# A change to a kernel

A Trainium2 kernel in raw Bass. Each change is traced through the code before it is run; then its result is given, and at the end why.

## The inputs

From the reference program:

~~~python
D_MODEL = 1024
BATCH = 1
SEQ = 512
DEPTH = 2
DEC_BATCH = 1
DEC_SEQ = 32
PAST_LEN = 256
CHUNK = 64
Q_BLOCK = 128
N_HEADS = 8
HEAD_DIM = 64
V_DIM = 2 * HEAD_DIM
ATTN_QK = N_HEADS * HEAD_DIM
ATTN_V = N_HEADS * V_DIM
D_LRU = D_MODEL
LRU_BLOCKS = 16
LRU_BW = D_LRU // LRU_BLOCKS
CONV_W = 4
LRU_C = 8.0
D_FF = 4 * D_MODEL
EPS = 1e-6
NEG = -1e30
IN_SIZES = (ATTN_QK, ATTN_QK, ATTN_QK, ATTN_QK, ATTN_V, D_LRU, D_LRU, D_MODEL, D_MODEL)
D_IN = 4 * ATTN_QK + ATTN_V + 2 * D_LRU + 2 * D_MODEL
kernel_name = "hybrid_diffattn_rglru_streaming_step"
_drawn_inputs = setup_inputs
def setup_inputs(seed: int = 0) -> dict:
    key = jax.random.key(seed)
    ks = jax.random.split(key, 32)
    f32 = jnp.float32
    nrm = lambda k, s, sc: jax.random.normal(k, s, f32) * sc
    gain = lambda k, s: 1.0 + 0.05 * jax.random.normal(k, s, f32)
    u = jax.random.uniform(ks[20], (DEPTH, D_LRU), f32, 0.9, 0.999)
    a_base = u ** (1.0 / LRU_C)
    lru_lambda = jnp.log(a_base) - jnp.log1p(-a_base)
    return {
        'x_prompt': nrm(ks[0], (BATCH, SEQ, D_MODEL), 1.0),
        'x_sample': nrm(ks[1], (DEC_BATCH, DEC_SEQ, D_MODEL), 1.0),
        'cache_k': nrm(ks[2], (DEPTH, DEC_BATCH, PAST_LEN, 2 * N_HEADS, HEAD_DIM), 1.0),
        'cache_v': nrm(ks[3], (DEPTH, DEC_BATCH, PAST_LEN, N_HEADS, V_DIM), 1.0),
        'state_conv': nrm(ks[4], (DEPTH, DEC_BATCH, CONV_W - 1, D_LRU), 1.0),
        'state_lru': nrm(ks[5], (DEPTH, DEC_BATCH, D_LRU), 0.5),
        'w_in': nrm(ks[6], (DEPTH, D_MODEL, D_IN), D_MODEL ** -0.5),
        'lambda_q1': nrm(ks[7], (DEPTH, HEAD_DIM), 0.1),
        'lambda_k1': nrm(ks[8], (DEPTH, HEAD_DIM), 0.1),
        'lambda_q2': nrm(ks[9], (DEPTH, HEAD_DIM), 0.1),
        'lambda_k2': nrm(ks[10], (DEPTH, HEAD_DIM), 0.1),
        'g_sub': gain(ks[11], (DEPTH, V_DIM)),
        'conv_w': nrm(ks[12], (DEPTH, CONV_W, D_LRU), CONV_W ** -0.5),
        'conv_b': nrm(ks[13], (DEPTH, D_LRU), 0.01),
        'w_rg': nrm(ks[14], (DEPTH, LRU_BLOCKS, LRU_BW, LRU_BW), LRU_BW ** -0.5),
        'b_rg': nrm(ks[15], (DEPTH, D_LRU), 0.01),
        'w_ig': nrm(ks[16], (DEPTH, LRU_BLOCKS, LRU_BW, LRU_BW), LRU_BW ** -0.5),
        'b_ig': nrm(ks[17], (DEPTH, D_LRU), 0.01),
        'lru_lambda': lru_lambda,
        'w_branch_attn': nrm(ks[18], (DEPTH, ATTN_V, D_MODEL), ATTN_V ** -0.5),
        'w_branch_lru': nrm(ks[19], (DEPTH, D_LRU, D_MODEL), D_LRU ** -0.5),
        'w_out': nrm(ks[21], (DEPTH, D_MODEL, D_MODEL), D_MODEL ** -0.5),
        'w_up': nrm(ks[22], (DEPTH, D_MODEL, D_FF), D_MODEL ** -0.5),
        'w_down': nrm(ks[23], (DEPTH, D_FF, D_MODEL), D_FF ** -0.5),
        'g_mix_pre': gain(ks[24], (DEPTH, D_MODEL)),
        'g_mix_post': gain(ks[25], (DEPTH, D_MODEL)),
        'g_mlp_pre': gain(ks[26], (DEPTH, D_MODEL)),
        'g_mlp_post': gain(ks[27], (DEPTH, D_MODEL)),
    }
def setup_inputs(seed=0):
    import zlib
    import numpy as np
    out = dict(_drawn_inputs(seed))
    spreads = {}
    factors = {'lambda_q2': 3.328, 'b_rg': 29.665, 'b_ig': 8.0}
    for name, (base, spread) in spreads.items():
        noise = np.random.default_rng([zlib.crc32(name.encode()), seed]).standard_normal(out[name].shape)
        drawn = base * np.exp(spread * noise) if base else spread * noise
        out[name] = __import__('jax').numpy.asarray(drawn.astype(out[name].dtype))
    for name, factor in factors.items():
        out[name] = (out[name] * factor).astype(out[name].dtype)
    return out
~~~

## The kernel

This version passes the check below. Parts that the changes do not touch are left out, as marked.

~~~python
import math
from contextlib import ExitStack
import concourse.bass as bass
from concourse import mybir
P = 128
ALU = mybir.AluOpType
ACT = mybir.ActivationFunctionType
F32 = mybir.dt.float32
F32R = mybir.dt.float32r
EPS = 1e-6
NHEAD = 8
HD = 64
# ... lines 13 to 15 left out
KT = 8
NS = 32
NP_ = 512
NT = NS + NP_
HT = NT // 2
PAST = 256
NKS = PAST + NS
# ... lines 23 to 27 left out
TL = 144
# ... lines 29 to 39 left out
def need(eng, sem, value, first=False):
    if first or isinstance(value, int) and value <= 0:
        return
    eng.wait_ge(sem, value)
# ... lines 44 to 54 left out
def hybrid_encoder(nc, A, out):
    DEPTH = A["w_in"].shape[0]
    with ExitStack() as ctx:
        base = (nc.sbuf_base + 31) // 32 * 32
        arena = {}
        def at(name, shape, dt, offset):
            size = 4
            for s in shape[1:]:
                size *= s
            assert offset + size <= nc.sbuf_usable_end, (name, offset + size)
            arena[name] = (offset, size)
            return nc.alloc_sbuf_tensor_at(name, shape, dt, offset=offset)
# ... lines 67 to 77 left out
        def sem(name):
            return ctx.enter_context(nc.semaphore(name))
        TILE = NT * 4
# ... lines 81 to 90 left out
        bias_s = sb("bias_s", [NS, 2, NKS])
# ... lines 92 to 97 left out
        rs_tok = sb("rs_tok", [P, 5])
        mx = sb("mx", [P, 2, 4])
        neg_mx = sb("neg_mx", [P, 2, 4])
        lsum = sb("lsum", [P, 2, 4])
        rl = sb("rl", [P, 2, 4])
        rl2 = sb("rl2", [P, 2, 2])
        rs = sb("rs", [P, NT])
        last = sb("last", [P, 2, 8, KT])
        w_gate = sb("w_gate", [P, 2, 2, P])
        T = sb("T", [P, 2, NT])
        H_AT = room(2 * KT * TILE)
        h_hi = at("h_hi", [P, KT, NT], F32R, H_AT)
        h_lo = at("h_lo", [P, KT, NT], F32R, H_AT + KT * TILE)
        l_hi = at("l_hi", [P, KT, NT], F32R, H_AT)
        m_hi = at("m_hi", [P, KT, NT], F32R, H_AT + KT * TILE)
        BIG = room(4 * KT * TILE)
        O = at("O", [P, KT, NT], F32, BIG)
        o_lo = at("o_lo", [P, KT, NT], F32R, BIG)
        L = at("L", [P, KT, NT], F32, BIG + KT * TILE)
        l_lo = at("l_lo", [P, KT, NT], F32R, BIG + KT * TILE)
        GA = at("GA", [P, KT, NT], F32, BIG + 2 * KT * TILE)
        m_lo = at("m_lo", [P, KT, NT], F32R, BIG + 2 * KT * TILE)
        qk_hi = at("qk_hi", [P, 4, NT], F32R, BIG + 3 * KT * TILE)
        qk_lo = at("qk_lo", [P, 4, NT], F32R, BIG + 3 * KT * TILE + 4 * TILE)
        GB = at("GB", [P, KT, NT], F32, BIG + 3 * KT * TILE)
        u_hi = at("u_hi", [P, 16, NT], F32R, BIG)
        u_lo = at("u_lo", [P, 16, NT], F32R, BIG + 16 * TILE)
        V_AT = room(5 * 256 * 4 * 2 + 8192)
        v_hi = at("v_hi", [P, 5, 2, VD], F32R, V_AT)
        v_lo = at("v_lo", [P, 5, 2, VD], F32R, V_AT + 5120)
        pk_hi = at("pk_hi", [P, 2, PAST], F32R, V_AT + 10240)
        pk_lo = at("pk_lo", [P, 2, PAST], F32R, V_AT + 12288)
        pv_hi = at("pv_hi", [P, 2, 2 * VD], F32R, V_AT + 14336)
# ... lines 131 to 133 left out
        pt_hi = at("pt_hi", [P, 4 * P], F32R, S_AT)
        pt_lo = at("pt_lo", [P, 4 * P], F32R, S_AT + 2048)
        s1 = at("s1", [P, 1600], F32, S_AT + 4096)
        s2 = at("s2", [P, 2, 512], F32, S_AT + 10496)
        stage = at("stage", [P, 2, 5, P], F32, S_AT + 4096)
        sq_o = at("sq_o", [P, NT], F32, S_AT + 9216)
        rr_end = at("rr_end", [P, NT], F32, S_AT + 9216 + TILE)
        R_AT = room(7 * 552 * 4)
        U = at("U", [P, 2, 552], F32, R_AT)
        o_ = R_AT + 2 * 552 * 4
        uc, tr, aa, ti, tm = (at(n, [P, LW], F32, o_ + i * 552 * 4) for i, n in enumerate(["uc", "tr", "aa", "ti", "tm"]))
        pk_raw = at("pk_raw", [P, 2, 2, P], F32, o_ + 3 * 552 * 4)
# ... lines 146 to 151 stand in the diff
        rn = at("rn", [P, NT], F32, R_AT + 4576 + 3 * TILE)
        r2q = at("r2q", [P, NT], F32, R_AT + 4576 + 4 * TILE)
        x_in = at("x_in", [P, 5, KT * P], F32, BIG)
        rows = at("rows", [32, KT * P], F32, BIG + 5 * 4096)
        lq = at("lq", [P, 2, 4, HD], F32, BIG + 6 * 4096)
        lprod = at("lprod", [P, HD], F32, BIG + 7 * 4096)
        lsc = at("lsc", [P, 8, KT * 2], F32, BIG + 7 * 4096 + 256)
        gain_row = at("gain_row", [KT, P], F32, BIG + 7 * 4096 + 1024)
        y_out = at("y_out", [P, 5, 2, 512], F32, BIG)
        last_t = at("last_t", [P, P], F32, BIG + 5 * 4096)
        PJ = ctx.enter_context(nc.psum_tensor("PJ", [P, 2, 2, 512], F32))
        PX = ctx.enter_context(nc.psum_tensor("PX", [P, 4, 512], F32))
        w_landed = [sem(f"w_landed{i}") for i in range(WR + 1)]
        w_hi_ready, w_lo_ready, tile_done, evacuated = map(sem, ("w_hi_ready", "w_lo_ready", "tile_done", "evacuated"))
        x_landed = [sem(f"x_landed{g}") for g in range(5)]
        par_landed, lam_landed, gain_landed, gain_turned, gain_ready = map(sem, ("par_landed", "lam_landed", "gain_landed", "gain_turned", "gain_ready"))
        small_landed, x_in_act, x_in_dve = map(sem, ("small_landed", "x_in_act", "x_in_dve"))
        const_step, ident_ready = sem("const_step"), sem("ident_ready")
# ... lines 170 to 175 stand in the diff
            sem, ("y_squared", "y_summed", "y_ssq", "y_rs", "y_scaled", "x_new"))
# ... lines 177 to 182 stand in the diff
        v_stored = sem("v_stored")
        past_landed, past_turned, pk_hi_ready, pk_lo_ready, pv_hi_ready, pv_lo_ready = map(
            sem, ("past_landed", "past_turned", "pk_hi_ready", "pk_lo_ready", "pv_hi_ready", "pv_lo_ready"))
        bias_ready, scores_done, biased, max_ready, exp_done, norm_step, p_ready = map(
            sem, ("bias_ready", "scores_done", "biased", "max_ready", "exp_done", "norm_step", "p_ready"))
        p_turned, pt_hi_ready, pt_lo_ready, pv_done, o_placed = map(
            sem, ("p_turned", "pt_hi_ready", "pt_lo_ready", "pv_done", "o_placed"))
        o_squared, o_ssq, o_rs, o_normed, o_hi_ready, o_lo_ready = map(
            sem, ("o_squared", "o_ssq", "o_rs", "o_normed", "o_hi_ready", "o_lo_ready"))
        wg_zero, wg_landed, hist_ready, conv_first, conv_step, gates_done, lru_act, lru_step = map(
            sem, ("wg_zero", "wg_landed", "hist_ready", "conv_first", "conv_step", "gates_done", "lru_act", "lru_step"))
        gelu_done, ga_done, gb_done, l_hi_ready, l_lo_ready, b_scaled, m_hi_ready, m_lo_ready = map(
            sem, ("gelu_done", "ga_done", "gb_done", "l_hi_ready", "l_lo_ready", "b_scaled", "m_hi_ready", "m_lo_ready"))
        relu2_done, u_hi_ready, u_lo_ready, f_scaled = map(sem, ("relu2_done", "u_hi_ready", "u_lo_ready", "f_scaled"))
        f_gained, half_trio = sem("f_gained"), sem("half_trio")
        out_turned, last_turned, last_placed, out_stored = map(sem, ("out_turned", "last_turned", "last_placed", "out_stored"))
        out_placed, out_placed_dve = sem("out_placed"), sem("out_placed_dve")
        last_stored = sem("last_stored")
        def own_wait(eng):
            eng.nop(nofuse=True)
        def out_bank(grp, half):
            if grp in (1, 2):
                return PX[:, 2, :] if (grp, half) == (1, 0) else PJ[:, 1, 0, :] if (grp, half) == (1, 1) else PX[:, 3 * half, :]
            if grp == 3:
                return PX[:, 1, :] if half == 0 else PJ[:, 1, 1, :]
            return PJ[:, 0, half, :]
# ... lines 209 to 212 left out
        def mixer_tile(l, first, r, j):
            return TileNo(TL * l + first + 4 * r + j, j, deep=True, apart=2 * l + 1)
        def pair_tile(l, p, i):
            n = TL * l + 12 * p + i
# ... lines 217 to 222 left out
        def gate_b_tile(l, i):
            if i < 2:
                return TileNo(TL * l + T_GB + i, i, apart=2 * l + 1)
            return TileNo(TL * l + T_GB + i, i % WR, deep=True, apart=2 * l + 1)
        def out_tile(l, i):
            return TileNo(TL * l + T_WO + i, i % WR, deep=True, apart=2 * l + 1)
        def mlp_tile(l, c, later, j):
            n = TL * l + (T_MLP + 32 * c) + later + j
            if isinstance(n, int) and n == TL * l + T_MLP:
                return TileNo(n, WR, WR, 0, deep=True, apart=2 * l + 1)
            return TileNo(n, j, deep=True, apart=2 * l + 2)
        def trio_bank(j, h):
            return PJ[:, j, h, 0:HW[h]] if j < 2 else PX[:, 2 + h, 0:HW[h]]
# ... lines 236 to 245 left out
        def cols(g):
            return slice(0, P) if g == 0 else slice(NS + P * (g - 1), NS + P * g)
        def q_shape(qi):
            qs = Q_ORDER[qi]
            return (NS, NKS) if qs == 0 else (P, P * qs)
# ... lines 251 to 257 left out
        def turned_width(t):
            qi, heads = UNITS[t]
            return len(heads) * (3 * NS if Q_ORDER[qi] == 0 else P * Q_ORDER[qi])
        def turned_block(t, i, kt):
            qs = Q_ORDER[UNITS[t][0]]
            w, n = (NS, 3) if qs == 0 else (P, qs)
# ... lines 264 to 268 left out
        def v_sample_at(p):
            return L[0:NS, 2 * p + 1, 0:256]
        def proj(n):
            return PJ[:, n.slot % 2, :, 0:HT]
        def pre_gain(S, k):
            return first_gain[:, k:k + 1] if S == 0 else gain(S // 2, k, R_MPRE if S % 2 else R_GPRE)
        def x_bank(g, b):
            return PX[:, b, :] if g == 4 else PX[:, 2 + b, :] if g == 3 else PJ[:, g - 1, b, :]
# ... lines 277 to 293 left out
        def _(sp):
            def load_x(g):
                if g == 0:
                    sp.dma_start(x_in[0:NS, 0, :], A["x_sample"][0]).then_inc(x_landed[0], 16)
                else:
                    sp.dma_start(x_in[:, g, :], A["x_prompt"][0, P * (g - 1):P * g, :]).then_inc(x_landed[g], 16)
            def load(n, source):
                sp.wait_ge(tile_done, n.value - WR + 1)
                sp.dma_start(raw(n), source).then_inc(w_landed[n.slot], 16)
            def load_early(n, source):
                need(sp, tile_done, n.value - 2 * WR + 1)
# ... lines 305 to 307 left out
            def load_layer(l):
                def pair(p, first=0):
                    for j in range(first, 12):
                        load(TileNo(TL * l + 12 * p + j, j % WR), pair_source(l, p, j))
# ... lines 312 to 314 left out
                for first, name, block in ((T_GB, "w_in", 48), (T_WA, "w_branch_attn", 0), (T_WL, "w_branch_lru", 0), (T_WO, "w_out", 0)):
                    with sp.Fori(0, KT // WR) as r:
                        for j in range(WR):
                            load(TileNo(TL * l + first + WR * r + j, j), columns(name, l, block + WR * r + j))
# ... lines 319 to 347 left out
            for g in range(5):
# ... lines 349 to 351 left out
                sp.dma_start(to, y_out[0:NS if g == 0 else P, g, :, :].rearrange("p a b -> p (a b)")).then_inc(out_stored, 16)
            sp.wait_ge(out_stored, 16 * 5)
        @block.gpsimd
        def _(pool):
# ... lines 356 to 387 left out
                need(pool, pv_lo_ready, g, first=p == 0)
                if p > 0:
                    need(pool, lru_step, 24 * (g - 1), first=p == 1)
                elif l > 0:
                    pool.wait_ge(x_new, x_whole(2 * l))
                else:
                    pool.wait_ge(x_in_dve, 5)
                own_wait(pool)
                for m in range(2):
                    pool.dma_start(pk_raw[:, :, m, :], A["cache_k"][l, 0].rearrange("(a t) (m h) d -> m t a (h d)", t=P, m=2)[m][
                        :, :, P * p:P * p + P]).then_inc(past_landed, 16)
                pool.dma_start(pv_raw[:], A["cache_v"][l, 0].rearrange("(a t) h d -> t a (h d)", t=P)[
                    :, :, 256 * p:256 * p + 256]).then_inc(past_landed, 16)
# ... lines 401 to 406 stand in the diff
                c = 512 * m + P * p
                own_wait(pool)
                pool.dma_start(out["prompt_k"][l, 0].rearrange("(g t) h d -> t g (h d)", t=P)[:, :, c:c + P],
                               stage[:, m, 1:5, :]).then_inc(stored[m], 16)
                pool.dma_start(out["sample_k"][l, 0].rearrange("t h d -> t (h d)")[:, c:c + P], stage[0:NS, m, 0, :]).then_inc(stored[m], 16)
            def store_v(l, p):
                n = TL * l + 12 * p
                pool.wait_ge(evacuated, n + 5)
                own_wait(pool)
                pool.dma_start(out["prompt_v"][l, 0].rearrange("(g t) h d -> t g (h d)", t=P)[:, :, 256 * p:256 * p + 256],
                               v_rows_at(p)).then_inc(v_stored, 16)
                pool.wait_ge(evacuated, n + 6)
                own_wait(pool)
                pool.dma_start(out["sample_v"][l, 0].rearrange("t h d -> t (h d)")[:, 256 * p:256 * p + 256], v_sample_at(p)).then_inc(v_stored, 16)
            for l in range(DEPTH):
                for p in range(4):
                    g = 4 * l + p
                    if p == 0:
                        load_past(l, 0)
                    else:
                        past_lo(g)
                    for i in range(4):
                        pool.wait_ge(qk_hi_ready, 4 * g + i + 1)
# ... lines 430 to 435 stand in the diff
                    if p < 3:
                        load_past(l, p + 1)
                    load_gate_weights(l, p)
                with pool.Fori(0, KT) as i:
                    pool.wait_ge(m_hi_ready, KT * l + i + 1)
                    own_wait(pool)
                    pool.tensor_tensor(m_lo[:, i, :], GB[:, i, :], m_hi[:, i, :].bitcast(F32), ALU.subtract).then_inc(m_lo_ready, 1)
                for c in range(2):
                    with pool.Fori(0, 4) as r:
                        for j in range(4):
                            i = 4 * r + j
                            pool.wait_ge(u_hi_ready, 32 * l + 16 * c + i + 1)
# ... lines 448 to 460 left out
        def _(pe):
# ... lines 462 to 468 left out
            def gemm(n, src, k0, buf, free, first=True, end=True, ks=range(KT), waits=None):
# ... lines 470 to 472 left out
                for k in ks:
# ... lines 474 to 476 left out
                    for a, b in ((0, 0), (0, 1), (1, 0)):
                        for half in range(2):
                            mm = pe.matmul(PJ[:, buf, half, 0:HT], w[a], src[b][:, k0 + k, HT * half:HT * half + HT],
                                           start=first and k == 0 and a + b == 0, stop=end and k == KT - 1 and a == 1)
                if ks[-1] == KT - 1:
                    mm.then_inc(tile_done, 1)
            H = (h_hi, h_lo)
# ... lines 484 to 489 left out
            def half_sum(bank, src, start=True, stop=True):
                return pe.matmul(PX[:, bank, 0:src.shape[-1]], ones[:], src, start=start, stop=stop)
# ... lines 492 to 509 left out
            def turn_par():
# ... lines 511 to 514 left out
                for k in range(KT):
                    mm = pe.transpose(PX[:, 1, 32 * k:32 * k + 32], rows[0:32, P * k:P * k + P], ident[0:32, 0:32])
                mm.then_inc(par_turned, 1)
            def trio(S, tiles):
                l = S // 2
                n, n1, n2 = tiles
                for h in range(2):
                    for k in range(KT):
# ... lines 523 to 528 left out
                        if h == 1 and k == KT - 1:
                            mm.then_inc(tile_done, 1)
# ... lines 531 to 539 left out
                        if k == KT - 1:
                            mm.then_inc(tile_done if h == 1 else half_trio, 1)
# ... lines 542 to 549 left out
                        if h == 1 and k == KT - 1:
                            mm.then_inc(tile_done, 1)
# ... lines 552 to 563 left out
            def fourth(S, n):
# ... lines 565 to 571 left out
                half_gemm(n, H, 0, trio_bank(1, 1), 1, range(KT)).then_inc(tile_done, 1)
            def ones_sum(src, bank=0):
                for half in range(2):
                    mm = pe.matmul(PX[:, bank + half, 0:HT], ones[:], src[:, HT * half:HT * half + HT], start=True, stop=True)
                return mm
            def gates(l, p, u):
# ... lines 578 to 581 left out
                for j in range(2):
                    for half in range(2):
                        mm = pe.matmul(PX[:, 2 * j + half, 0:LH], w_gate[:, u, j, :], uc[:, LH * half:LH * half + LH], start=True, stop=True)
# ... lines 585 to 590 left out
            def turn_k(l, p, m):
                g = 4 * l + p
                n = TileNo(TL * l, 0) + 12 * p + 2 + m
# ... lines 594 to 597 left out
                for grp in range(5):
                    o = PX[:, 1, 0:P] if grp == 0 else PX[:, 0, P * (grp - 1):P * grp]
                    mm = pe.transpose(o, T[:, m % 2, cols(grp)], ident[:])
                mm.then_inc(k_turned, 1)
            def turn_past(l, p):
                g = 4 * l + p
                pe.wait_ge(past_landed, 48 * (g + 1))
                need(pe, pt_lo_ready, NU * g, first=p == 0)
                for m in range(2):
                    for a in range(2):
                        mm = pe.transpose(PX[:, 2, 256 * m + P * a:256 * m + P * a + P], pk_raw[:, a, m, :], ident[:])
                mm.then_inc(past_turned, 1)
            def v_groups(l, p, grps):
                n, n1 = pair_tile(l, p, 4), pair_tile(l, p, 5)
                assert n.hi == 0 or n.hi == 1
                his = w_hi[:, n.hi:3:2 - n.hi, :, :]
                los = w_lo[:, n.slot:n.slot + 2, :, :]
                for grp in grps:
                    if grp == 1:
# ... lines 617 to 627 stand in the diff
                        mm.then_inc(v_bank_done, 1)
                    if grp == 0:
                        mm.then_inc(tile_done, 2)
            def scores(l, p, s):
                g = 4 * l + p
                sg, qs, m = 10 * g + s, Q_ORDER[s // 2], s % 2
                if s == 0:
                    pe.wait_ge(qk_lo_ready, 4 * g + 4)
                    pe.wait_ge(pk_lo_ready, g + 1)
                    pe.wait_ge(k_staged, 2 * g + 2)
                need(pe, biased, 2 * sg, first=p + s == 0)
                QK = (qk_hi, qk_lo)
                PK = (pk_hi, pk_lo)
                R = (slice(0, HD), slice(HD, 2 * HD))
                if qs == 0:
                    for a, b in ((0, 0), (0, 1), (1, 0)):
                        for u in range(2):
                            pe.matmul(PX[:, u, 0:PAST], QK[a][R[u], m, 0:P], PK[b][R[u], m, :], start=a + b == 0, stop=a == 1)
                    for a, b in ((0, 0), (0, 1), (1, 0)):
                        for u in range(2):
                            mm = pe.matmul(PX[:, u, PAST:NKS], QK[a][R[u], m, 0:P], QK[b][R[u], 2 + m, 0:NS], start=a + b == 0, stop=a == 1)
                else:
                    kw = P * qs
                    for a, b in ((0, 0), (0, 1), (1, 0)):
                        for u in range(2):
                            mm = pe.matmul(PX[:, u, 0:kw], QK[a][R[u], m, cols(qs)], QK[b][R[u], 2 + m, NS:NS + kw], start=a + b == 0, stop=a == 1)
                mm.then_inc(scores_done, 1)
            def turn_p(l, p, t):
# ... lines 656 to 664 left out
                for i, u in enumerate(heads):
                    src = s1_at(qi, u)
                    for kt in range(3 if qs == 0 else qs):
                        o = turned_block(t, i, kt)
                        if qs > 0:
                            mm = pe.transpose(PX[:, 2, o], src[:, P * kt:P * kt + P], ident[:])
                        elif kt < 2:
                            mm = pe.transpose(PX[:, 2, o], src[:, P * kt:P * kt + P], ident[0:NS, 0:NS])
                        else:
                            mm = pe.transpose(PX[0:NS, 2, o], src[:, PAST:NKS], ident[0:NS, 0:NS])
                mm.then_inc(p_turned, 1)
            def weigh_v(l, p, t):
# ... lines 677 to 686 left out
                w = NS if qs == 0 else P
                for i, u in enumerate(heads):
                    for kt in kts:
                        o = turned_block(t, i, kt)
                        for a, b in ((0, 0), (0, 1), (1, 0)):
# ... lines 692 to 695 left out
                            else:
                                v, pt = V[a][0:NS, 0, u, :], PT[b][0:NS, o]
                            mm = pe.matmul(PX[:, 3, w * i:w * i + w], v, pt, start=kt == 0 and a + b == 0, stop=kt == kts[-1] and a == 1)
# ... lines 699 to 711 left out
            def down_end(l):
# ... lines 713 to 724 left out
                half_gemm(n, U_, 0, trio_bank(1, 1), 1, range(6, 8), end=False).then_inc(tile_done, 1)
                half_gemm(n1, U_, 8, trio_bank(1, 1), 1, range(KT), first=False).then_inc(tile_done, 1)
            pe.wait_ge(ident_ready, 1)
            pe.wait_ge(x_landed[0], 16)
            for k in range(KT):
                mm = pe.transpose(PX[:, 0, NS * k:NS * k + NS], x_in[0:NS, 0, P * k:P * k + P], ident[0:NS, 0:NS])
# ... lines 731 to 733 left out
            pe.transpose(PX[:, 1, 0:KT], gain_row[:], ident[0:KT, 0:KT]).then_inc(gain_turned, 1)
            turn_x(2)
            for l in range(DEPTH):
                for p in range(4):
                    g = 4 * l + p
                    n, n1, n2, n3 = (pair_tile(l, p, i) for i in range(4))
                    if p == 0:
# ... lines 741 to 743 left out
                        for grp in range(5):
                            mm = pe.matmul(PX[:, 0, 2 * grp:2 * grp + 2], rs[:, cols(grp)], ident[:, 0:2], start=True, stop=True)
# ... lines 746 to 763 left out
                    if p == 0:
                        pe.wait_ge(rs_tok_ready, l + 1)
# ... lines 766 to 817 left out
                half_gemm(n, M, 0, trio_bank(0, 1), 1, range(4, 8)).then_inc(tile_done, 1)
                half_gemm(n1, M, 0, trio_bank(1, 1), 1, range(KT)).then_inc(tile_done, 1)
# ... lines 820 to 835 left out
            pe.transpose(PX[:, 3, 0:P], last[:].rearrange("p l r k -> p (l r k)"), ident[:]).then_inc(last_turned, 1)
            for grp in range(5):
                for half in range(2):
                    pe.wait_ge(x_new, x_count(2 * DEPTH) + 5 * (grp > 2) + 3 + 2 * half)
                    if grp == 2 and half == 1:
                        pe.wait_ge(last_placed, 1)
                    if grp == 3 and half == 0:
                        pe.wait_ge(y_rs, 4 * 2 * DEPTH)
                    if grp == 4:
                        pe.wait_ge(out_placed, half + 1)
                    for k in range(4):
                        mm = pe.transpose(out_bank(grp, half)[:, P * k:P * k + P], X[:, 4 * half + k, cols(grp)], ident[:])
                    mm.then_inc(out_turned, 1)
        @block.scalar
        def _(act):
            def split_hi(n, first=False):
                act.wait_ge(w_landed[n.slot], n.landed())
                need(act, tile_done, n.held, first=first)
# ... lines 854 to 856 left out
            def h_chunk(S, h, c):
# ... lines 858 to 863 left out
                for k in CHUNKS[c]:
                    act.activation(h_hi[:, k, HC[h]], X[:, k, HC[h]], ACT.Copy, scale=pre_gain(S, k)).then_inc(h_hi_ready, 1)
# ... lines 866 to 868 left out
            def half_log(dst, ssq, value, done, h):
                act.wait_ge(ssq, value)
                act.activation(dst[:, HC[h]], PX[:, h, 0:HW[h]], ACT.Ln, scale=1.0 / (KT * P), bias=eps_col[:, 0:1]).then_inc(done, 1)
# ... lines 872 to 889 left out
            def mix_out(l, i, h=None):
# ... lines 891 to 893 left out
                else:
                    act.wait_ge(tile_done, n.value + 1)
# ... lines 896 to 947 left out
            def qk_split(l, p, i):
                g = 4 * l + p
                act.wait_ge(evacuated, TL * l + 12 * p + i + 1)
                act.activation(qk_hi[:, i, :], T[:, i % 2, :], ACT.Copy).then_inc(qk_hi_ready, 1)
            def stage_k(l, p, m):
# ... lines 953 to 957 left out
                act.activation(stage[0:NS, m, 0, :], PX[0:NS, 1, 0:P], ACT.Copy)
                act.activation(stage[:, m, 1:5, :], PX[:, 0, :].rearrange("p (g c) -> p g c", c=P), ACT.Copy).then_inc(k_staged, 1)
            def v_split(l, p):
                n = TL * l + 12 * p
# ... lines 962 to 964 left out
                act.activation(v_hi[0:NS, 0, :, :].rearrange("p u c -> p (u c)"), v_sample_at(p), ACT.Copy).then_inc(v_hi_ready, 1)
            def past_split(l, p):
                g = 4 * l + p
                act.wait_ge(past_turned, g + 1)
                act.activation(pk_hi[:], PX[:, 2, :].rearrange("p (m c) -> p m c", m=2), ACT.Copy).then_inc(pk_hi_ready, 1)
# ... lines 970 to 978 left out
            def p_split(l, p, t):
# ... lines 980 to 983 left out
                act.activation(pt_hi[:, 0:w], PX[:, 2, 0:w], ACT.Copy).then_inc(pt_hi_ready, 1)
            def place_o(l, p, t):
                qi, heads = UNITS[t]
                act.wait_ge(pv_done, NU * (4 * l + p) + t + 1)
                c = cols(Q_ORDER[qi]) if Q_ORDER[qi] else slice(0, NS)
                w = c.stop - c.start
                act.activation(O[:, 2 * p + heads[0]:2 * p + heads[-1] + 1, c],
                               PX[:, 3, 0:w * len(heads)].rearrange("p (u c) -> p u c", u=len(heads)), ACT.Copy).then_inc(o_placed, 1)
            def gelu(l, p, u):
                act.wait_ge(evacuated, TL * l + 12 * p + 8 + u + 1)
                act.wait_ge(v_stored, 32 * (4 * l + p + 1))
                act.activation(L[:, 2 * p + u, :], T[:, u, :], ACT.Gelu_apprx_tanh).then_inc(gelu_done, 1)
            def gate_a(l, p, u):
                act.wait_ge(evacuated, TL * l + 12 * p + 10 + u + 1)
                act.activation(GA[:, 2 * p + u, :], T[:, u, :], ACT.Tanh, scale=0.5).then_inc(ga_done, 1)
            def conv_start(l, p, u):
                g2 = 2 * (4 * l + p) + u
                f = 2 * p + u
                act.wait_ge(evacuated, TL * l + 12 * p + 6 + u + 1)
                need(act, lru_step, 12 * g2 if u == 0 else 12 * g2 - 9, first=p + u == 0)
                act.activation(uc[:], U[:, u, 0:LW], ACT.Identity, scale=gain(l, f, R_CW), bias=gain(l, f, R_CB)).then_inc(conv_first, 1)
            def gate_acts(l, p, u):
# ... lines 1006 to 1010 left out
                for j, t in enumerate((tr, ti)):
                    act.activation(t[:].rearrange("p (a b) -> p a b", a=2), PX[:, 2 * j:2 * j + 2, 0:LH], ACT.Tanh, scale=0.5,
# ... lines 1013 to 1026 left out
            def sub_log(l, p, u):
# ... lines 1028 to 1030 left out
                act.activation(halves(rr(p)), PX[:, 2:4, 0:HT], ACT.Ln, scale=1.0 / VD, bias=eps_col[:, 0:1]).then_inc(o_rs, 1)
# ... lines 1032 to 1108 left out
            for l in range(DEPTH):
# ... lines 1110 to 1194 left out
                with act.Fori(0, KT // 4) as r:
                    for j in range(4):
                        n, i = mixer_tile(l, T_WA, r, j), 4 * r + j
                        split_hi(n + 2)
                        if j == 0:
                            act.wait_ge(tile_done, TL * l + T_WA)
# ... lines 1201 to 1222 left out
                for c in range(2):
# ... lines 1224 to 1226 left out
                    if c == 0:
                        down_four(l, c, 0)
                        act.wait_ge(x_ssq, 3 * l + 3)
                        act.activation(halves(r2q[:]), PX[:, 0:2, 0:HT], ACT.Ln, scale=1.0 / (KT * P), bias=eps_col[:, 0:1]).then_inc(x_rs, 1)
# ... lines 1231 to 1245 left out
            act.activation(last_t[:], PX[:, 3, 0:P], ACT.Copy).then_inc(last_placed, 1)
            for grp in range(5):
                nr = NS if grp == 0 else P
                for half in range(2 if grp < 3 else 1):
                    act.wait_ge(out_turned, 2 * grp + half + 1)
                    act.activation(y_out[0:nr, grp, half, :], out_bank(grp, half)[0:nr, :], ACT.Copy).then_inc(out_placed, 1)
        @block.vector
        def _(dve):
# ... lines 1254 to 1256 left out
            def h_rest(S, h, c):
                for k in CHUNKS[c]:
                    dve.wait_ge(h_hi_ready, 16 * S + 8 * h + k + 1)
                    dve.scalar_tensor_tensor(out=h_lo[:, k, HC[h]], in0=X[:, k, HC[h]], scalar=pre_gain(S, k),
                                             in1=h_hi[:, k, HC[h]].bitcast(F32), op0=ALU.mult, op1=ALU.subtract).then_inc(h_lo_ready, 1)
            def x_sum(l, k):
                if k > 0:
# ... lines 1264 to 1266 left out
                    dve.tensor_tensor(acc_x[:], acc_x[:], sq[:, k % 2, :], ALU.add).then_inc(x_summed, 1)
            def y_sum(l, s, t, c=slice(0, NT)):
# ... lines 1269 to 1271 left out
                dve.tensor_tensor(acc_y[:, c], acc_y[:, c], sq[:, t % 2, c], ALU.add).then_inc(y_summed, 1)
            def x_chunk(l, s, h, c):
# ... lines 1274 to 1283 left out
                dve.tensor_tensor(X[:, kk, HC[h]], X[:, kk, HC[h]], Y[:, kk, HC[h]], ALU.add).then_inc(x_new, 1)
# ... lines 1285 to 1314 left out
            def first_two_out(S):
# ... lines 1316 to 1330 left out
                for j in range(2):
                    dve.wait_ge(tile_done, n.value + j + 1)
# ... lines 1333 to 1336 left out
            def f_last(l, h):
# ... lines 1338 to 1340 left out
                else:
                    dve.wait_ge(tile_done, n.value + 1)
                i = dve.tensor_tensor(Y[:, 7, HC[h]], Y[:, 7, HC[h]], trio_bank(1, h), ALU.add)
# ... lines 1344 to 1350 left out
            def times_rs(dst, n):
                dve.wait_ge(tile_done, n.value + 1)
                dve.tensor_tensor(halves(dst), proj(n), halves(rs[:]), ALU.mult).then_inc(evacuated, 1)
            def qk_tile(l, p, i):
# ... lines 1355 to 1360 left out
                if p > 0:
                    times_rs(T[:, i % 2, :], n)
                else:
                    dve.wait_ge(tile_done, n.value + 1)
                    dve.tensor_tensor(T[:, i % 2, HC[0]], trio_bank(2 if i == 2 else 1, 0), rs[:, HC[0]], ALU.mult)
                    dve.tensor_tensor(T[:, i % 2, HC[1]], trio_bank(2 if i == 2 else 1, 1), rs[:, HC[1]], ALU.mult).then_inc(evacuated, 1)
            def v_rows(l, p, bank):
                g = 4 * l + p
                if bank < 2:
                    dve.wait_ge(v_bank_done, 2 * g + bank + 1)
                    for grp in (2 * bank, 2 * bank + 1):
                        i = dve.tensor_scalar(v_rows_at(p)[:, grp, :], PJ[:, 0, bank, 256 * (grp % 2):256 * (grp % 2) + 256],
# ... lines 1373 to 1379 stand in the diff
                g = 4 * l + p
                dve.wait_ge(v_hi_ready, 2 * g + 1)
                dve.tensor_tensor(v_lo[:, 1:5, :, :].rearrange("p g u c -> p g (u c)"), v_rows_at(p),
                                  v_hi[:, 1:5, :, :].rearrange("p g u c -> p g (u c)").bitcast(F32), ALU.subtract).then_inc(v_lo_ready, 1)
                dve.wait_ge(v_hi_ready, 2 * g + 2)
                dve.tensor_tensor(v_lo[0:NS, 0, :, :].rearrange("p u c -> p (u c)"), v_sample_at(p),
                                  v_hi[0:NS, 0, :, :].rearrange("p u c -> p (u c)").bitcast(F32), ALU.subtract).then_inc(v_lo_ready, 1)
            def u_tile(l, p, u):
                g2 = 2 * (4 * l + p) + u
                n = TileNo(TL * l, 0) + (12 * p + 6 + u)
                f = 2 * p + u
                dve.tensor_copy(U[:, u, 0:3], par[:, f, 16 * l + R_SC:16 * l + R_SC + 3])
                dve.memset(U[:, u, PR:PR + 3], 0.0)
                dve.memset(U[:, u, 550:552], 0.0)
                dve.wait_ge(tile_done, n.value + 1)
                dve.tensor_tensor(U[:, u, 3:3 + NS], PJ[:, n.slot % 2, 0, 0:NS], rs[:, 0:NS], ALU.mult)
                dve.tensor_tensor(U[:, u, 38:38 + HT - NS], PJ[:, n.slot % 2, 0, NS:HT], rs[:, NS:HT], ALU.mult)
                dve.tensor_tensor(U[:, u, 38 + HT - NS:38 + NP_], PJ[:, n.slot % 2, 1, 0:HT], rs[:, HT:NT], ALU.mult).then_inc(evacuated, 1)
            def gated_tile(l, p, i):
# ... lines 1399 to 1404 left out
                times_rs(T[:, i % 2, :], TileNo(TL * l, 0) + (12 * p + 8 + i))
# ... lines 1406 to 1416 left out
            def bias_max(l, p, s):
# ... lines 1418 to 1432 left out
                for u in range(2):
                    if (qi, m) == (2, 0):
                        dve.wait_ge(p_turned, NU * g + u + 1)
                    dve.tensor_tensor_reduce(out=s1_at(qi, u) if m == 0 else s2_at(qi, u), in0=PX[0:nr, u, 0:w],
                                             in1=bias_s[:, u, :] if nr == NS else bias_p[:, u, NP_ - w:NP_],
                                             scale=1.0, scalar=-3.0e38, op0=ALU.add, op1=ALU.max,
# ... lines 1439 to 1441 left out
            def combine(l, p, qi):
# ... lines 1443 to 1451 left out
                for u in range(2):
                    dve.wait_ge(norm_step, n + 3 + u)
                    dve.scalar_tensor_tensor(out=s1_at(qi, u), in0=s2_at(qi, u), scalar=rl2[0:nr, b, u:u + 1], in1=s1_at(qi, u),
                                             op0=ALU.mult, op1=ALU.add).then_inc(p_ready, 1)
            def p_split(l, p, t):
# ... lines 1457 to 1459 left out
                dve.tensor_tensor(pt_lo[:, 0:w], PX[:, 2, 0:w], pt_hi[:, 0:w].bitcast(F32), ALU.subtract).then_inc(pt_lo_ready, 1)
            def past_lo(l, p):
                dve.wait_ge(pk_hi_ready, 4 * l + p + 1)
                dve.tensor_tensor(pk_lo[:], PX[:, 2, :].rearrange("p (m c) -> p m c", m=2), pk_hi[:].bitcast(F32), ALU.subtract).then_inc(pk_lo_ready, 1)
            def conv(l, p, u):
                g2, f = 2 * (4 * l + p) + u, 2 * p + u
                dve.wait_ge(conv_first, g2 + 1)
                for j in range(1, CW):
                    if j > 1:
                        dve.wait_ge(conv_step, 3 * g2 + j - 1)
                    dve.scalar_tensor_tensor(out=uc[:], in0=U[:, u, j:j + LW], scalar=gain(l, f, R_CW + j), in1=uc[:],
                                             op0=ALU.mult, op1=ALU.add).then_inc(conv_step, 1)
            def lru_a(l, p, u):
# ... lines 1473 to 1478 left out
                dve.scalar_tensor_tensor(out=tm[:], in0=tm[:], scalar=1.0, in1=tr[:], op0=ALU.add, op1=ALU.mult).then_inc(lru_step, 1)
                dve.scalar_tensor_tensor(out=ti[:], in0=ti[:], scalar=1.0, in1=uc[:], op0=ALU.add, op1=ALU.mult).then_inc(lru_step, 1)
            def lru_b(l, p, u):
# ... lines 1482 to 1486 left out
                dve.tensor_tensor_scan(tm[:, 0:NS], aa[:, 0:NS], ti[:, 0:NS], gain(l, f, R_SL), ALU.mult, ALU.add).then_inc(lru_step, 1)
                dve.tensor_tensor_scan(tm[:, PR:PR + NP_], aa[:, PR:PR + NP_], ti[:, PR:PR + NP_], 0.0, ALU.mult, ALU.add).then_inc(lru_step, 1)
                dve.wait_ge(gelu_done, g2 + 1)
                dve.wait_ge(lru_step, 12 * g2 + 6)
                dve.tensor_tensor(L[:, f, 0:NS], L[:, f, 0:NS], tm[:, 0:NS], ALU.mult).then_inc(lru_step, 1)
                dve.tensor_tensor(L[:, f, NS:NT], L[:, f, NS:NT], tm[:, PR:PR + NP_], ALU.mult).then_inc(lru_step, 1)
                dve.tensor_copy(last[:, l, 0:3, f], U[:, u, 547:550]).then_inc(lru_step, 1)
                dve.tensor_copy(last[:, l, 3:6, f], U[:, u, NS:NS + 3]).then_inc(lru_step, 1)
                dve.tensor_copy(last[:, l, 6:7, f], tm[:, PR + NP_ - 1:PR + NP_]).then_inc(lru_step, 1)
                dve.tensor_copy(last[:, l, 7:8, f], tm[:, NS - 1:NS]).then_inc(lru_step, 1)
# ... lines 1497 to 1501 left out
            def up_four(l, c, r):
                first = isinstance(r, int) and c == 0
                for j in range(4):
# ... lines 1505 to 1507 left out
                    if not (first and j < 2):
                        dve.wait_ge(u_lo_ready, 16 * (2 * l + c) + 4 * r + j - 1)
                        dve.wait_ge(tile_done, n.value + 1)
# ... lines 1511 to 1520 left out
            def f_tile(l, m):
                n = mlp_tile(l, 1, 16 + 2 * m - 2 * (m % 2), 2 * (m % 2))
                dve.wait_ge(tile_done, n.value + 2)
                for half in range(2):
                    cl = slice(HT * half, HT * half + HT)
                    dve.tensor_tensor(Y[:, m, cl], Y[:, m, cl], PJ[:, m % 2, half, 0:HT], ALU.add).then_inc(evacuated, 1)
# ... lines 1527 to 1530 left out
            def down_four(l, c, r):
                for j in range(2):
# ... lines 1533 to 1535 left out
                    if c == 0:
                        dve.wait_ge(tile_done, n.value + 2)
                        for half in range(2):
# ... lines 1539 to 1541 left out
                            dve.tensor_copy(Y[:, m, cl], PJ[:, j, half, 0:HT]).then_inc(evacuated, 1)
# ... lines 1543 to 1570 left out
            def place_x(g):
                if g == 0:
                    dve.wait_ge(x_turned, 1)
                    dve.tensor_copy(X[:, :, 0:NS], PX[:, 0, 0:256].rearrange("p (k c) -> p k c", k=KT)).then_inc(x_in_dve, 1)
# ... lines 1575 to 1580 left out
            dve.tensor_copy(first_gain[:], PX[:, 1, 0:KT]).then_inc(gain_ready, 1)
# ... lines 1582 to 1597 left out
            dve.tensor_copy(par[:], PX[:, 1, 0:256].rearrange("p (k r) -> p k r", r=32)).then_inc(par_step, 1)
# ... lines 1599 to 1618 left out
            for l in range(DEPTH):
                for j in range(2):
                    i = dve.tensor_tensor_reduce(out=lprod[:], in0=lq[:, l, 2 * j, :], in1=lq[:, l, 2 * j + 1, :], scale=1.0, scalar=0.0,
                                                 op0=ALU.mult, op1=ALU.add, accum_out=lsc[:, 6, 2 * l + j:2 * l + j + 1])
# ... lines 1623 to 1630 left out
            link(dve.tensor_scalar(lsc[:, 3, :], lsc[:, 1, :], 2.0, None, ALU.add))
# ... lines 1632 to 1636 left out
            for t in range(terms - 2, 0, -1):
                link(dve.scalar_tensor_tensor(out=lsc[:, 5, :], in0=lsc[:, 5, :], scalar=1.0 / (2 * t + 1), in1=lsc[:, 4, :],
                                              op0=ALU.add, op1=ALU.mult))
            link(dve.scalar_tensor_tensor(out=lsc[:, 5, :], in0=lsc[:, 5, :], scalar=1.0, in1=lsc[:, 3, :], op0=ALU.add, op1=ALU.mult))
            link(dve.scalar_tensor_tensor(out=lsc[:, 5, :], in0=lsc[:, 5, :], scalar=2.0, in1=lsc[:, 2, :], op0=ALU.mult, op1=ALU.add))
# ... lines 1642 to 1644 left out
            for l in range(DEPTH):
                link(dve.tensor_tensor(neg_lam[:, l:l + 1], lsc[:, 7, 2 * l + 1:2 * l + 2], lsc[:, 7, 2 * l:2 * l + 1], ALU.subtract))
                link(dve.tensor_scalar(neg_lam[:, l:l + 1], neg_lam[:, l:l + 1], -lam_init[l], None, ALU.add))
            first_two_out(0)
            for l in range(DEPTH):
                for p in range(4):
                    for i in range(5):
                        if p > 0 or i == 4:
                            split_lo(pair_tile(l, p, i + 1 if i < 4 else 6))
                        if i == 3 and p > 0:
                            split_lo(pair_tile(l, p, 5))
                        if i == 2 and p > 0:
                            lru_a(l, p - 1, 0)
                        if i == 3 and p > 0:
                            conv(l, p - 1, 1)
                            lru_b(l, p - 1, 0)
                        if i == 2 and p == 0:
                            split_lo(pair_tile(l, p, 5))
                        if p > 0 and i < 4 or i in (2, 3):
# ... lines 1664 to 1670 stand in the diff
                            first_bias()
                        if i == 3 and p > 0:
                            sub_norm(l, p - 1, 0)
                        if i == 4:
                            if p == 0:
                                dve.wait_ge(rs_tok_ready, l + 1)
                                past_lo(l, p)
                            else:
                                lru_a(l, p - 1, 1)
                            v_rows(l, p, 0)
                            if p > 0:
                                lru_b(l, p - 1, 1)
                            v_rows(l, p, 1)
# ... lines 1684 to 1732 left out
                with dve.Fori(0, KT // 4) as r:
                    for j in range(4):
# ... lines 1735 to 1738 left out
                        dve.wait_ge(tile_done, n.value + 1)
                        dve.wait_ge(ga_done, 8 * (l + 1))
                        dve.scalar_tensor_tensor(out=halves(GA[:, i, :]), in0=halves(GA[:, i, :]), scalar=1.0, in1=proj(n),
                                                 op0=ALU.add, op1=ALU.mult).then_inc(evacuated, 1)
                with dve.Fori(0, KT // 4) as r:
                    for j in range(4):
                        n, i = mixer_tile(l, T_WL, r, j), 4 * r + j
                        split_lo(n + 2)
                        dve.wait_ge(tile_done, n.value + 1)
                        dve.wait_ge(gb_done, 8 * (l + 1))
                        dve.scalar_tensor_tensor(out=halves(GB[:, i, :]), in0=halves(GB[:, i, :]), scalar=1.0, in1=proj(n),
                                                 op0=ALU.add, op1=ALU.mult).then_inc(evacuated, 1)
                        dve.wait_ge(evacuated, n.value + 1)
                        dve.tensor_tensor(GB[:, i, :], GB[:, i, :], GA[:, i, :], ALU.add).then_inc(b_scaled, 1)
# ... lines 1753 to 1787 left out
            for grp in range(3, 5):
                dve.wait_ge(out_turned, 2 * grp + 2)
                dve.tensor_copy(y_out[:, grp, 1, :], out_bank(grp, 1)).then_inc(out_placed_dve, 1)
# ... lines 1791 to 1813 left out
~~~

## The check

Each version is built for the chip and then run in the instruction-level simulator with its race detector on. The run must end, and the outputs must be finite and agree with the reference within bounds. A version can fail by a data race, a semaphore race, a deadlock, NaN or inf, wrong values, a read of memory that it has not written, or a refusal by the build. The simulator fills memory that was never written with NaN and refuses most reads of bytes that still belong to an earlier tile.

## Change 1, to the kernel above

~~~diff
--- before.py
+++ after.py
@@ -146,6 +146,7 @@
         pv_raw = at("pv_raw", [P, 2, 2 * VD], F32, o_ + 4 * 552 * 4)
         first_raw = at("first_raw", [P, KT, P], F32, R_AT)
         first_lo = at("first_lo", [P, KT, P], F32R, R_AT)
+        h_sample = at("h_sample", [P, KT, 2, NS], F32R, R_AT)
         acc_x = at("acc_x", [P, NT], F32, R_AT)
         acc_y = at("acc_y", [P, NT], F32, R_AT + 4576)
         sq = at("sq", [P, 2, NT], F32, R_AT + 4576 + TILE)
@@ -170,6 +171,7 @@
         lambda_chain, param_chain = sem("lambda_chain"), sem("param_chain")
         x_turned, par_turned, par_step, lam_step, lam_act = map(
             sem, ("x_turned", "par_turned", "par_step", "lam_step", "lam_act"))
+        h_sample_ready = sem("h_sample_ready")
         h_hi_ready, h_lo_ready, x_squared, x_summed, x_ssq, x_rs = map(
             sem, ("h_hi_ready", "h_lo_ready", "x_squared", "x_summed", "x_ssq", "x_rs"))
         y_squared, y_summed, y_ssq, y_rs, y_scaled, x_new = map(
@@ -177,6 +179,7 @@
         half_done, half_evacuated, first_halves_out, xsq_ready = map(
             sem, ("half_done", "half_evacuated", "first_halves_out", "xsq_ready"))
         rs_turned, rs_tok_ready = sem("rs_turned"), sem("rs_tok_ready")
+        rs_tok_own, v_sample_low = sem("rs_tok_own"), sem("v_sample_low")
         qk_hi_ready, qk_lo_ready, k_turned, k_staged = map(sem, ("qk_hi_ready", "qk_lo_ready", "k_turned", "k_staged"))
         v_bank_done, v_hi_ready, v_lo_ready = sem("v_bank_done"), sem("v_hi_ready"), sem("v_lo_ready")
         stored = [sem("stored0"), sem("stored1")]
@@ -401,6 +404,10 @@
             def past_lo(g):
                 pool.wait_ge(pv_hi_ready, g + 1)
                 pool.tensor_tensor(pv_lo[:], pv_raw[:], pv_hi[:].bitcast(F32), ALU.subtract).then_inc(pv_lo_ready, 1)
+            def sample_copies(l):
+                pool.wait_ge(tile_done, TL * l + 1)
+                pool.tensor_copy(h_sample[:, :, 0, :], h_hi[:, :, 0:NS])
+                pool.tensor_copy(h_sample[:, :, 1, :], h_lo[:, :, 0:NS]).then_inc(h_sample_ready, 1)
             def store_k(l, p, m):
                 g = 4 * l + p
                 pool.wait_ge(k_staged, 2 * g + m + 1)
@@ -430,6 +437,8 @@
                         pool.tensor_tensor(qk_lo[:, i, :], T[:, i % 2, :], qk_hi[:, i, :].bitcast(F32), ALU.subtract).then_inc(qk_lo_ready, 1)
                         if i >= 2:
                             store_k(l, p, i - 2)
+                        if i == 1 and p == 0:
+                            sample_copies(l)
                     if p == 0:
                         past_lo(g)
                     store_v(l, p)
@@ -617,11 +626,21 @@
                         tile_in(n1)
                         pe.wait_ge(evacuated, n.value - (3 if p == 0 else 1))
                     if grp == 0:
+                        if p == 0:
+                            pe.wait_ge(h_sample_ready, l + 1)
                         pe.wait_ge(evacuated, n.value)
                     at_ = PJ[:, 1, 0, 0:256] if grp == 0 else PJ[:, 0, (grp - 1) // 2, 256 * ((grp - 1) % 2):][:, 0:256]
                     o = at_.rearrange("p (u c) -> p u c", u=2)
                     for k in range(KT):
                         w = (his[:, :, k, :], los[:, :, k, :])
+                        if grp == 0:
+                            both = h_sample[:, k, :, :].rearrange("p a t -> p (a t)")
+                            if k < KT - 1:
+                                pe.matmul(o[0:2 * NS], both, w[0], start=k == 0, stop=False)
+                            mm = pe.matmul(o[0:NS], h_hi[:, k, 0:NS], w[1], start=False, stop=False)
+                            if k == KT - 1:
+                                mm = pe.matmul(o[0:2 * NS], both, w[0], start=False, stop=True)
+                            continue
                         for a, b in ((0, 0), (0, 1), (1, 0)):
                             mm = pe.matmul(o, H[a][:, k, cols(grp)], w[b], start=k == 0 and a + b == 0, stop=k == KT - 1 and a == 1)
                     if grp in (2, 4):
@@ -1373,7 +1392,10 @@
                                               rs_tok[:, grp + 1:grp + 2], None, ALU.mult)
                 else:
                     dve.wait_ge(tile_done, TL * l + 12 * p + 6)
-                    i = dve.tensor_scalar(v_sample_at(p), PJ[0:NS, 1, 0, 0:256], rs_tok[0:NS, 0:1], None, ALU.mult)
+                    dve.tensor_scalar(v_sample_at(p), PJ[NS:2 * NS, 1, 0, 0:256], rs_tok[NS:2 * NS, 0:1], None, ALU.mult).then_inc(v_sample_low, 1)
+                    dve.wait_ge(v_sample_low, g + 1)
+                    i = dve.scalar_tensor_tensor(out=v_sample_at(p), in0=PJ[0:NS, 1, 0, 0:256], scalar=rs_tok[0:NS, 0:1],
+                                                 in1=v_sample_at(p), op0=ALU.mult, op1=ALU.add)
                 if bank > 0:
                     i.then_inc(evacuated, 1)
             def v_split_lo(l, p):
@@ -1664,7 +1686,9 @@
                             qk_tile(l, p, i)
                         if i == 3 and p == 0:
                             dve.wait_ge(rs_turned, l + 1)
-                            dve.tensor_copy(rs_tok[:], PX[:, 0, 0:10].rearrange("p (g c) -> p g c", c=2)[:, :, 0]).then_inc(rs_tok_ready, 1)
+                            dve.tensor_copy(rs_tok[:], PX[:, 0, 0:10].rearrange("p (g c) -> p g c", c=2)[:, :, 0]).then_inc(rs_tok_own, 1)
+                            dve.wait_ge(rs_tok_own, l + 1)
+                            dve.tensor_copy(rs_tok[NS:2 * NS, 0:1], PX[0:NS, 0, 0:1]).then_inc(rs_tok_ready, 1)
                         if i == 0 and p > 0:
                             past_lo(l, p)
                         if i == 3 and l + p == 0:
~~~

### Trace

1. Hunks in order.
 - `h_sample`: [P, 8, 2, 32] F32R at `R_AT`, 8·2·32·4 = 2048 bytes per partition.
 - Semaphores `h_sample_ready`, `rs_tok_own`, `v_sample_low` are added.
 - Pool: `sample_copies(l)`, two copies out of `h_hi` and `h_lo`, called at `i == 1 and p == 0`.
 - PE `v_groups`, `grp == 0`: a wait at `p == 0`; a 64-row stationary `both`; output in partitions 0:64 of `PJ[:, 1, 0, 0:256]`.
 - DVE `v_rows`, last case: a scale of rows 32:64 into `v_sample_at(p)`, then a multiply-add of rows 0:32.
 - DVE `rs_tok`: a second copy into `rs_tok[NS:2 * NS, 0:1]`.

2. Who else owns the bytes of `h_sample`? It spans R_AT+0 to R_AT+2047. `U` is at `R_AT`, 2·552·4 = 4416 bytes, so `h_sample` lies over `U[:, 0, 0:512]`. `first_raw` and `first_lo` (4096 bytes) and `acc_x` (2176 bytes) also start at `R_AT`. `acc_y` starts at R_AT+4576 and `pk_raw` at R_AT+4416+6624, both clear of it. No new space is needed.

3. Is the pool write at p = 0 safe against the older names? The copies come after `pool.wait_ge(tile_done, TL * l + 1)`. A matmul semaphore rises on completion, and matmuls complete in program order, so tile TL·l has been consumed. The pool has also passed `qk_hi_ready` at 4g + 2, which needs `evacuated` for tiles 0 and 1. The exact readers of `first_lo` stand in omitted lines; no printed line contradicts this ordering. For l = 1, the p = 3 conv of the layer before lies behind the mixer and MLP.

4. Are `h_hi` and `h_lo` complete for the copies? Tile 0 contracts over all eight k with both parts, and its completion is the wait, so every 0:NS column has been written. The second copy carries the increment; each Q7 core works in order on its own partitions, and the instruction completes only when all eight signal, so 1 in `h_sample_ready` covers both copies. Later writers of that region (`l_hi`, `m_hi`) follow the V tiles, which follow this semaphore.

5. Could the new PE wait deadlock? PE at p = 0, grp 0 waits for `h_sample_ready >= l + 1`. The pool needs `qk_hi_ready >= 16l + 2`, thus tiles 0 and 1, and tile_done TL·l + 1. Those precede V tiles 4 and 5 on PE. Nothing printed makes the pool's first two trips need the V result.

6. PSUM accumulation for grp 0. k = 0: `both`·w[0] with `start=True` clears quadrants 0 and 1 of the bank and overwrites rows 0:64; then `h_hi`·w[1] adds to rows 0:32. k = 3: two adding matmuls. k = 7: the first is skipped, `h_hi`·w[1] adds, then `both`·w[0] with `stop=True`. Each k contributes hi·hi and hi·lo in rows 0:32 and lo·hi in rows 32:64, the three products as before. `both` is [P, 64] and contiguous, since a and t merge with steps 32 and 1. The output is 256 columns, within one bank.

7. DVE side. `tensor_scalar` reads `PJ[NS:2 * NS, ...]` (PSUM) and writes partitions 0:32; its only SBUF input is the scalar at partition 32. The following operation has one PSUM tensor, one SBUF tensor and an SBUF scalar, all from partition 0. Neither has two PSUM tensors or two SBUF tensor inputs. `v_sample_low` reaches g + 1 = 4l + p + 1, one per call, so the read of L is ordered after its write.

8. `rs_tok`: the first copy writes rows 0:128 of all five columns; `rs_tok_own` orders the overwrite of rows 32:64 of column 0 with PX rows 0:32, the sample tokens' factor. `rs_tok_ready` still rises once per layer, now on the second copy, and the PE wait on it is l + 1. This closes.

9. How long must `h_sample` live? The pool fills it once per layer, at p = 0. The PE expression `both = h_sample[:, k, :, :]` has no condition on p, so grp 0 reads it at p = 0, 1, 2, 3. At p = 0, who overwrites it and when? `u_tile(l, 0, 0)` writes `U[:, 0, 0:3]`, `U[:, 0, 3:35]`, the three columns from `PR`, and `U[:, 0, 38:550]`. This covers the `h_sample` bytes.

10. Does `u_tile(l, 0, 0)` surely run before the p = 1 read? Its last write increments `evacuated`; `conv_start` waits for `TL * l + 12 * p + 6 + u + 1`, so u = 0 is count TL·l + 7. At p = 1, grp 0 does `pe.wait_ge(evacuated, n.value)` with n.value = TL·l + 16. So yes, on every schedule: the p = 1 matmuls take `U[:, 0, 64k:64k + 64]` as the stationary operand in place of token columns of h. No second `sample_copies` exists for p ≥ 1.

11. Is this instead a race? The p = 0 writes of U are ordered before the read by `evacuated >= 16`. The p = 1 `u_tile` writes follow count 18 of `evacuated` (`store_v` takes the sample V at n + 6), and that `v_rows` call waited for `tile_done >= TL * l + 18`, after the PE reads. At p = 0 likewise, tile_done TL·l + 6 precedes the U write. Both directions are ordered. The bytes were written and are finite: recurrent-branch inputs, zeros and conv history. So neither NaN nor unwritten memory arises.

12. Effect: at p = 1, rows 0:32 become U·w_hi plus h_hi·w_lo, and rows 32:64 another U block. `v_sample_at(1)` is then unrelated to x·w_v and is stored to `sample_v` heads 2 and 3; p = 2 and 3 do the same for heads 4 to 7. U values are of order one, so the error is as large as the values, and it also flows into sample attention.

13. Forecast: the certain fault is the overwritten `h_sample` from p = 1 on, ordered and finite. The smaller doubts are the omitted uses of `first_lo` and a builder objection to reading F32 bytes as F32R through an alias; no printed line supports either as an earlier failure. Wrong values are expected.

Verdict before the run: it gives wrong values (chance of passing: 4 in 100).

### Result

The version read memory that it had not written, or went out of bounds.

~~~text
RuntimeError: Attempt to read data for sbuf tensor h_sample_113 (id: 70) accessed memory that's potentially conflicting with
  - U_103 (line 66, 
~~~

## Trying a fix

Steps 9 and 10 found the overwrite; only the outcome differs. `U_103` owns bytes at `R_AT` where PE reads `h_sample_113`, and the simulator refuses that read. The message is cut after "(line 66, ", so any further names are missing. The repair needs bytes dead at every pair: `pt_hi`, refilled after `pv_done`.

~~~diff
--- before.py
+++ after.py
@@ -133,4 +133,5 @@
         Y = at("Y", [P, KT, NT], F32, V_AT)
         pt_hi = at("pt_hi", [P, 4 * P], F32R, S_AT)
+        h_sample = at("h_sample", [P, KT, 2, NS], F32R, S_AT)
         pt_lo = at("pt_lo", [P, 4 * P], F32R, S_AT + 2048)
         s1 = at("s1", [P, 1600], F32, S_AT + 4096)
@@ -147,5 +148,4 @@
         first_raw = at("first_raw", [P, KT, P], F32, R_AT)
         first_lo = at("first_lo", [P, KT, P], F32R, R_AT)
-        h_sample = at("h_sample", [P, KT, 2, NS], F32R, R_AT)
         acc_x = at("acc_x", [P, NT], F32, R_AT)
         acc_y = at("acc_y", [P, NT], F32, R_AT + 4576)
@@ -405,6 +405,7 @@
                 pool.wait_ge(pv_hi_ready, g + 1)
                 pool.tensor_tensor(pv_lo[:], pv_raw[:], pv_hi[:].bitcast(F32), ALU.subtract).then_inc(pv_lo_ready, 1)
-            def sample_copies(l):
+            def sample_copies(l, p):
                 pool.wait_ge(tile_done, TL * l + 1)
+                need(pool, pv_done, NU * (4 * l + p))
                 pool.tensor_copy(h_sample[:, :, 0, :], h_hi[:, :, 0:NS])
                 pool.tensor_copy(h_sample[:, :, 1, :], h_lo[:, :, 0:NS]).then_inc(h_sample_ready, 1)
@@ -438,6 +439,6 @@
                         if i >= 2:
                             store_k(l, p, i - 2)
-                        if i == 1 and p == 0:
-                            sample_copies(l)
+                        if i == 1:
+                            sample_copies(l, p)
                     if p == 0:
                         past_lo(g)
@@ -627,6 +628,5 @@
                         pe.wait_ge(evacuated, n.value - (3 if p == 0 else 1))
                     if grp == 0:
-                        if p == 0:
-                            pe.wait_ge(h_sample_ready, l + 1)
+                        pe.wait_ge(h_sample_ready, 4 * l + p + 1)
                         pe.wait_ge(evacuated, n.value)
                     at_ = PJ[:, 1, 0, 0:256] if grp == 0 else PJ[:, 0, (grp - 1) // 2, 256 * ((grp - 1) % 2):][:, 0:256]
~~~

`h_sample` fills exactly the 2048 bytes of `pt_hi`, so no space is added. The pool refills it once per pair after `NU * (4 * l + p)` counts of `pv_done`, PE waits for count 4l + p + 1, and ACT writes `pt_hi` again only after a later `p_turned`. The risks are left-out lines: a `turn_p` ahead of group 0, another user of these bytes, or a wait cycle. The order of `past_lo` and `sub_norm` makes these unlikely. A numerical or race fault hidden by the first refusal also remains possible. Chance of passing: 80 in 100.

The patched version failed with a data race.

~~~text
RaceCondition: Single-core race (core 0)
WRITE(h_sample_97) without proper synchronization with prior op READ(w_hi_52) which is DVE instruction #80, but this WRITE is only synchronized with DVE instructions through #79.
Prior Instruction I-18773 : DVE TensorTensor wait:S[w_hi_ready]>=6 out=[dt.float32r@w_lo_51_set+1024:[[4096, 128], [1, 1024]]] in=[dt.float32@w_raw_50_set+1024:[[4096, 128], [1, 1024]], dt.float32@w_hi_52_set+2048:[[5120, 128], [1, 1024]]] op=AluOpType.subtract  update:S[w_lo_ready]++1
Current Instruction I-1352 :  PL TensorCopy wait:S[tile_done]>=1 out=[dt.float32r@h_sample_97_set:[[512, 128], [64, 8], [1, 32]]] in=[dt.float32r@h_hi_73_set:[[4352, 128], [544, 8], [1, 32]]] 
~~~

### A second try, on top of the first

The run shows the first patch fell short: the new place is not free. The `w_hi_52` line shows rows of 5120 elements, five slots of 1024. Instruction I-18773 reads it at +2048, slot 2, and the race shows that slot meeting `pt_hi`. `tile_done` >= 1 does not order that DVE read before I-1352. V tiles use slot 2 (`n.hi:3:2 - n.hi`) while `stage` holds keys from S_AT+4096, so slot 2 likely ends there at the latest and slot 4 by S_AT+12288. The 2048 bytes of `s2[:, 1, :]`, S_AT+12544 to S_AT+14592, lie beyond. Their last read, in `combine`, precedes `p_ready`, `turn_p` and `pv_done`, so the added pool wait covers them. `rr_end` also overlaps, but its name and `rr(p)` suggest use only after the last pair.

~~~diff
--- before.py
+++ after.py
@@ -133,5 +133,5 @@
         Y = at("Y", [P, KT, NT], F32, V_AT)
         pt_hi = at("pt_hi", [P, 4 * P], F32R, S_AT)
-        h_sample = at("h_sample", [P, KT, 2, NS], F32R, S_AT)
+        h_sample = at("h_sample", [P, KT, 2, NS], F32R, S_AT + 12544)
         pt_lo = at("pt_lo", [P, 4 * P], F32R, S_AT + 2048)
         s1 = at("s1", [P, 1600], F32, S_AT + 4096)
~~~

The copies now land past every slot of `w_hi`, as its five-slot row implies, and in bytes that attention alone uses until the last pair. The next writer, `bias_max` with m = 1, follows `scores_done`, which PE raises after group 0, so both directions are ordered. The space total stays the same. The main risk is `rr(p)` naming `rr_end` for earlier pairs, which would race with the refill; a left-out alias or a hidden numerical fault weighs less. Chance of passing: 69 in 100.

The patched version passed the check.

The run bears out the placement on `s2[:, 1, :]` and the refill at each pair. It is a simulator pass; the patched version was not run on a chip. The fault is cured and the 64-row product kept, but one fill per layer becomes four. The place of `w_hi`, the bodies of `rr(p)` and `s2_at`, and the waits at the head of `turn_p` stand in left-out lines, so the tries inferred them. No run tested the wait on `pv_done` alone.

## Why change 1 failed

The rule that decides is the check's: the simulator refuses most reads of bytes that another tensor has taken since, and here it refused this one. Before the change, grp 0 read the sample columns of `h_hi` and `h_lo` directly, in bytes that, by the printed allocations, only `l_hi` and `m_hi` share.

By the code a chip would be harmed too: columns of `U` would serve as token columns, giving wrong sample V from p = 1 (not run).

The trace in hindsight. Steps 9 and 10 hold and decide the case. Step 11 is right that the accesses are ordered and that the bytes were written, as `U`, and are finite. It went wrong in the conclusion about unwritten memory in "So neither NaN nor unwritten memory arises". It assumed that ordered, finite bytes leave only wrong values. It tested races and NaN, but not the check's own sentence that the simulator "refuses most reads of bytes that still belong to an earlier tile". By the printed waits the run stops at the first grp 0 matmul of p = 1, before any output can be compared. Both `at(...)` calls with `R_AT` and the printed rule showed this.

Step 12's arithmetic describes what would follow without the checker, and step 13 should have put the refused read first. Of the doubts in step 13, the F32R alias drew no objection from the build, since the runs reached execution. The doubt about `first_lo` is not settled by the patched version, which moves `h_sample` off those bytes.

To carry over. When a buffer filled once per layer is laid over another tensor's bytes and read on every trip, list the writes under the other name up to the last read. Even when the overwrite is ordered and its data finite, this simulator refuses most such later reads under the first name as reads of another tensor's bytes, before any values are compared. A new place needs the same list, including the tensors whose allocation is not printed.
